# A change to a kernel

A Trainium2 kernel in raw Bass. Each change is traced through the code before it is run; then its result is given, and at the end why.

## The inputs

From the reference program:

~~~python
D_MODEL = 1024
BATCH = 1
SEQ = 512
DEPTH = 2
DEC_BATCH = 8
DEC_SEQ = 4
PAST_LEN = 1024
PAGE_SIZE = 128
N_BRANCH = 4
D_BR = D_MODEL // N_BRANCH
HEAD_DIM = 64
N_HEADS = D_BR // HEAD_DIM
CONV_W = 3
POOL_WINDOWS = (2, 4, 8, 16)
POOL_GROUP = D_BR // len(POOL_WINDOWS)
POOL_CTX = max(POOL_WINDOWS) - 1
RANK_W = D_MODEL // 16
RANK_A = D_MODEL // 16
RANK_G = D_MODEL // 8
D_CONV_IN = 3 * D_BR
D_RWKV_IN = 3 * D_BR + RANK_W + RANK_A + RANK_G
D_POOL_IN = D_BR
D_SB_IN = 3 * D_BR
D_IN = D_CONV_IN + D_RWKV_IN + D_POOL_IN + D_SB_IN
IN_SPLITS = (D_CONV_IN, D_CONV_IN + D_RWKV_IN, D_CONV_IN + D_RWKV_IN + D_POOL_IN)
RWKV_SPLITS = (D_BR, 2 * D_BR, 3 * D_BR, 3 * D_BR + RANK_W, 3 * D_BR + RANK_W + RANK_A)
D_FF = ((8 * D_MODEL // 3 + 127) // 128) * 128
N_MOD = 9
SB_BLOCK = 128
SB_BIAS_INIT = -8.0
EPS = 1e-6
LNX_EPS = 64e-5
kernel_name = 'hybrid_conv_rwkv7_pool_stickbreak_step'
~~~

The reference program's inputs, by name, type and shape:

~~~text
x_prompt: float32 [1, 512, 1024]
x_sample: float32 [8, 4, 1024]
c_prompt: float32 [1, 1024]
c_sample: float32 [8, 1024]
cache_k: float32 [2, 80, 128, 4, 64]
cache_v: float32 [2, 80, 128, 4, 64]
page_table: int32 [8, 8]
state_conv: float32 [2, 8, 2, 256]
state_shift: float32 [2, 8, 1024]
state_wkv: float32 [2, 8, 4, 64, 64]
state_pool: float32 [2, 8, 15, 256]
ada_w: float32 [2, 1024, 9216]
ada_b: float32 [2, 9216]
norm_g: float32 [2, 3, 1024]
w_ffn_up: float32 [2, 2, 1024, 5632]
w_ffn_down: float32 [2, 2, 2816, 1024]
w_in: float32 [2, 1024, 2816]
conv_w: float32 [2, 3, 256]
rwkv_mu: float32 [2, 1024]
rwkv_w0: float32 [2, 256]
rwkv_w2: float32 [2, 64, 256]
rwkv_a0: float32 [2, 256]
rwkv_a2: float32 [2, 64, 256]
rwkv_g2: float32 [2, 128, 256]
rwkv_k_k: float32 [2, 256]
rwkv_k_a: float32 [2, 256]
rwkv_r_k: float32 [2, 256]
rwkv_lnx_g: float32 [2, 256]
rwkv_lnx_b: float32 [2, 256]
pool_w: float32 [2, 4, 64, 64]
pool_scale: float32 [2, 256]
q_norm_g: float32 [2, 64]
k_norm_g: float32 [2, 64]
sb_bias: float32 [2, 4]
w_gate: float32 [2, 4, 1024, 1024]
w_branch: float32 [2, 4, 256, 1024]
w_out: float32 [2, 1024, 1024]
~~~

## The kernel

This version passes the check below. Parts that the changes do not touch are left out, as marked.

~~~python
from contextlib import ExitStack
import numpy as np
import concourse.bass as bass
from concourse import mybir
F32 = mybir.dt.float32
I32 = mybir.dt.int32
ALU = mybir.AluOpType
ACT = mybir.ActivationFunctionType
P = 128
D_MODEL, DEPTH = 1024, 2
KT = D_MODEL // P
TP, NSEQ, TD = 512, 8, 4
TS = NSEQ * TD
T = TP + TS
HALF = T // 2
# ... lines 16 to 21 left out
NIN = D_IN // P
# ... lines 23 to 89 left out
            "M3": (10, 14)}[name][q]
UP_ACT = {"copy": (1, 2), "gate1": (3, 5), "gate2": (4, 6)}
UP_DVE = {"U2": (1, 6), "U3": (2, 8), "third": (3, 9), "c21": (4, 10), "c12": (5, 11), "hid": (7, 12)}
SEG = {0: (0, 0, 512), 1: (1, 0, 384), 2: (2, 0, 256), 3: (1, 384, 128)}
OFF = {kt: 512 * b + c for kt, (b, c, _) in SEG.items()}
BRANCH_ORDER = (2, 0, 3, 1)
BRANCH_ROWS = (4, 0, 6)
FILLS = 48
SPLIT = (2, 10)
PLAIN_FILLS = FILLS - 4 * (SPLIT[1] - SPLIT[0])
# ... lines 100 to 107 stand in the diff
    return f if f < 4 * SPLIT[0] else f - 4 * (SPLIT[1] - SPLIT[0])
ADA_FIRST, ADA_UP = 8, 28
CHUNK = 4
assert ADA_FIRST + ADA_UP == 9 * CHUNK
PAIRS = 10
SINGLE = FT - 2 * PAIRS
QUARTER = HALF // 2
HID_ROOM = (8, 9, 10, 11, 12, 13, 14, 4, 5, 6, 7, 0, 1, 2, 3)
MOD_ORDER = (0, 1, 2, 3, 4, 6, 7, 5, 8)
def chunk_of(l, f, r):
# ... lines 118 to 121 left out
    before = [(a, b, c) for a in range(DEPTH) for b in range(2) for c in range(1, PAIRS + 1)
              if (a, b, c) < (l, f, r) and chunk_of(a, b, c) is not None]
# ... lines 124 to 127 left out
    before = [1 for a in range(DEPTH) for b in range(3) if (a, b) < (l, n) and norm_chunk(a, b) is not None]
# ... lines 129 to 175 left out
def last_part(l, stage, n):
    if stage == "in":
        k = 4 * n + 4
    elif stage == "gate":
# ... lines 180 to 185 left out
    def __init__(self, sem, per_layer, credit=0, unit=1):
        self.sem, self.per_layer, self.credit, self.unit = sem, per_layer, credit, unit
    def upto(self, layer, n):
        return layer * (self.per_layer * self.unit) + (n * self.unit + self.credit)
def build(nc, xT, cT, cst_d, lp_d, pages_d, w_ada, w_up, w_down, w_in, w_gate, w_branch, w_out,
          cache_d, x_kept, o_y, o_k, o_v, o_conv, o_shift, o_wkv, o_pool):
    ctx = ExitStack()
    with ctx:
# ... lines 194 to 199 left out
        proj = sb("proj", [P, NIN, T])
# ... lines 201 to 211 left out
        hid, merged = proj, proj
# ... lines 213 to 284 left out
        r_, k_, v_ = y[:, 2:4, :], proj[:, 16:18, :], proj[:, 18:20, :]
        xt2 = proj[:, 20:22, :]
        kkv, bv = proj[:, 8:10, :], proj[:, 10:12, :]
        gg, bon = proj[:, 12:14, :], proj[:, 14:16, :]
# ... lines 289 to 307 left out
        rtail = sb("rtail", [P, 3 * 256 + 4 + 16])
        sat = rtail[:, 0:256]
        sbd = rtail[:, 256:512].rearrange("p (f n) -> p f n", f=2)
        stmp = rtail[:, 512:768].rearrange("p (f n) -> p f n", f=2)
        pend = rtail[:, 768:772].rearrange("p (f n) -> p f n", f=2)
        pends = rtail[:, 772:788].rearrange("p (f n) -> p f n", f=2)
# ... lines 314 to 322 left out
        side_rooms = (side, proj[:, 14:18, :].rearrange("p a n -> p (a n)")[:, 0:PANEL])
        def front_room(i):
            if i < 2:
                return ws[:, PANEL * i:PANEL * i + PANEL]
            v = y[:, 0:4, :] if i == 7 else proj[:, 4 * i - 8:4 * i - 4, :]
            return v.rearrange("p a n -> p (a n)")[:, 0:PANEL]
        def mod_room(n, k):
# ... lines 330 to 332 left out
            return proj[:, a:a + 4, :].rearrange("p a n -> p (a n)")[:, 0:PANEL]
# ... lines 334 to 343 left out
        gate1, gate2 = gt[:, 0, 0:HALF], gt[:, 0, HALF:T]
        c12, c21 = gt[:, 1, 0:HALF], gt[:, 1, HALF:T]
        in_first, in_second, in_third = last_inner[:, :], masked_room[:, 544:544 + HALF], rtail[:, 512:512 + HALF]
        ps = ctx.enter_context(nc.psum_tensor("ps", [P, 8, 512], F32))
        ahead = ws[:, 1024:2048].rearrange("p (s k m) -> p s k m", s=2, k=4)
        def ahead_sum(i):
            return ahead[:, i] if i < 2 else wsum1[:, i]
        def up_act(engine, l, f, q, name):
            engine.wait_ge(wi_act.sem, wi_act.upto(l, 6 * f + UP_ACT[name][q]))
        def up_dve(engine, l, f, q, name):
# ... lines 354 to 359 stand in the diff
            if i == 2:
                return (tsum[:, t, 0:2, QUARTER:HALF] if t else u[:, 4:6, QUARTER:HALF])
            if t == 0:
                v = stage_out[:, 0:HALF] if i == 3 else rtail[:, HALF * i:HALF * i + HALF]
                return v.rearrange("p (k n) -> p k n", k=2)
            n = 3 * (t - 1) + (0, 1, None, 2)[i]
            v = proj[:, 20 + n // 2, HALF * (n % 2):HALF * (n % 2) + HALF] if n < 4 else \
                u[:, n - 4, HALF:T] if n < 8 else last_inner[:, :]
            return v.rearrange("p (k n) -> p k n", k=2)
        def hid_sum(c, i, k):
            if c == 0 and (i, k) == (3, 3):
# ... lines 371 to 375 left out
            return hid_sums[2][:, 4 * (0, 2, 3, 1)[i] + k, :]
        def split_tok(i, k):
            return mix_tok[:, i, k, :]
        def split_sums(l, g):
            gate, room = (load_number(l, "gate", 2 * g + i) % R for i in range(2))
            a21 = ring[:, gate, 0:4 * 256].rearrange("p (k m) -> p k m", k=4)[:, :, P:256]
            s1, s2, s4 = (ring[:, room, 512 * i:512 * i + 512].rearrange("p (k m) -> p k m", k=4) for i in (1, 2, 3))
            return s1, s2, a21, s4
        def in_out(j, c, hf):
            return proj[:, 2 * IN_ORDER[j] + c, hf * HALF:hf * HALF + HALF]
# ... lines 386 to 392 stand in the diff
            w = ring[:, load_number(l, "in", j) % R, :].rearrange("p (k m) -> p k m", k=KT)
            return w[:, 0:4, 0:P], w[:, 4:8, 0:P], w[:, 0:4, P:256], w[:, 4:8, P:256]
        def in_products(engine, l, j, n):
            engine.wait_ge(is_pe.sem, is_pe.upto(l, 6 * IN_SPLIT.index(j) + n))
        def in_weights(engine, l, j, n):
            engine.wait_ge(is_weights.sem, is_weights.upto(l, 3 * IN_SPLIT.index(j) + n))
        def in_act(engine, l, j, name):
            engine.wait_ge(is_act.sem, is_act.upto(l, len(IN_ACT) * IN_SPLIT.index(j) + IN_ACT[name]))
        def in_dve(engine, l, j, name):
            engine.wait_ge(is_dve.sem, is_dve.upto(l, len(IN_DVE) * IN_SPLIT.index(j) + IN_DVE[name]))
# ... lines 403 to 506 left out
        in_done = signal("proj_halves", 44)
# ... lines 508 to 512 left out
        is_weights = signal("in_weight_sums", 3 * len(IN_SPLIT))
        is_last = signal("in_last_weight_sums", len(IN_SPLIT))
        is_pe = signal("in_products", 6 * len(IN_SPLIT))
        is_act = signal("in_scalar", len(IN_ACT) * len(IN_SPLIT))
        is_dve = signal("in_vector", len(IN_DVE) * len(IN_SPLIT))
# ... lines 518 to 535 left out
        vt_act = signal("v_tokens", 1)
# ... lines 537 to 674 left out
        def _(pool):
            pool.dma_start(pages[:, :], pages_d).then_inc(pages_loaded.sem, 16)
            pool.wait_ge(pages_loaded.sem, 16)
            for l in range(DEPTH):
# ... lines 679 to 686 left out
                def block_sums(stage, place, unit, n):
# ... lines 688 to 692 left out
                    elif stage in ("down0", "down1") and place == 1:
                        pair_pe(pool, l, int(stage[-1]), PAIRS, "4.3")
                    elif l or unit >= 2:
# ... lines 696 to 715 left out
                def first_ahead_sums(f):
# ... lines 717 to 719 left out
                    elif l:
# ... lines 721 to 818 left out
                    pool.wait_ge(x_saved.sem, x_saved.upto(l, 1))
                    pool.wait_ge(up_done.sem, up_done.upto(l, U0[1] + 16))
                    pool.wait_ge(us_done.sem, us_done.upto(l, 2))
                    nc.gpsimd.tensor_tensor(mix_tok[:, 0], b12, b11, ALU.subtract).then_inc(sp_sums.sem, 1)
                    pool.wait_ge(sp_sums.sem, sp_sums.upto(l, 1))
                    nc.gpsimd.tensor_tensor(mix_tok[:, 1], b22, mix_tok[:, 0], ALU.subtract).then_inc(sp_sums.sem, 1)
                    pool.wait_ge(sp_sums.sem, sp_sums.upto(l, 2))
                    nc.gpsimd.tensor_tensor(mix_tok[:, 3], b21, mix_tok[:, 1], ALU.subtract).then_inc(sp_sums.sem, 1)
                    nc.gpsimd.tensor_tensor(mix_tok[:, 2], b22, b12, ALU.subtract).then_inc(sp_sums.sem, 1)
                def in_weight_sums(j):
                    panel_wait(pool, l, "in", j)
# ... lines 830 to 836 stand in the diff
                        in_products(pool, l, 9, 5)
                    nc.gpsimd.tensor_tensor(s1, a21, a22, ALU.add).then_inc(is_weights.sem, 1)
                    in_weights(pool, l, j, 1)
                    nc.gpsimd.tensor_tensor(s2, s1, a11, ALU.subtract).then_inc(is_weights.sem, 1)
                    nc.gpsimd.tensor_tensor(a21, a11, a21, ALU.subtract).then_inc(is_weights.sem, 1)
                def in_last_weight_sum(j):
                    a11, a12, a21, a22 = in_blocks(l, j)
                    in_products(pool, l, j, 3)
                    in_weights(pool, l, j, 2)
                    nc.gpsimd.tensor_tensor(a12, a12, in_rooms(j)[1], ALU.subtract).then_inc(is_last.sem, 1)
# ... lines 847 to 856 left out
                    nc.gpsimd.tensor_tensor(s1, a21, a22, ALU.add).then_inc(sp_weights.sem, 1)
                    pool.wait_ge(sp_weights.sem, sp_weights.upto(l, done + 1))
                    nc.gpsimd.tensor_tensor(s2, s1, a11, ALU.subtract).then_inc(sp_weights.sem, 1)
                    nc.gpsimd.tensor_tensor(s3, a11, a21, ALU.subtract).then_inc(sp_weights.sem, 1)
                    pool.wait_ge(sp_weights.sem, sp_weights.upto(l, done + 2))
                    nc.gpsimd.tensor_tensor(s4, a12, s2, ALU.subtract).then_inc(sp_weights.sem, 1)
                weight_sums(0)
                pool.wait_ge(x_done.sem, x_done.upto(l, 8))
                in_weight_sums(1)
                mix_token_sums()
# ... lines 867 to 873 stand in the diff
                        pool.dma_start(to[a:a + HD, :, :], proj[HD - a:P - a, at:at + 2, 0:TP])\
                            .then_inc(qk_turned.sem, 16)
                cache_loads(4, 16)
                in_weight_sums(7)
                in_weight_sums(8)
                cache_loads(16, 20)
                in_weight_sums(9)
                cache_loads(20, 24)
                in_last_weight_sum(7)
                cache_loads(24, 28)
                in_last_weight_sum(8)
                cache_loads(28, 32)
                in_last_weight_sum(9)
                in_weight_sums(10)
                in_last_weight_sum(10)
# ... lines 889 to 897 left out
        def _(pe_):
# ... lines 899 to 914 left out
            def sum_squares(l, n):
                if n:
                    pe_.wait_ge(dn_act.sem, dn_act.upto(l, 4 * n))
                elif l:
# ... lines 919 to 960 left out
            def ffn(l, f):
# ... lines 962 to 964 left out
                elif l:
# ... lines 966 to 991 left out
                def pair(r):
# ... lines 993 to 1035 left out
                    def five(a):
                        if first:
                            up_dve(pe_, l, f, a, "c12")
# ... lines 1039 to 1041 left out
                    if first:
                        up_dve(pe_, l, f, 1, "c21")
# ... lines 1044 to 1110 left out
                up_dve(pe_, l, f, 0, "U2")
# ... lines 1112 to 1116 left out
                up_dve(pe_, l, f, 0, "U3")
# ... lines 1118 to 1123 left out
                up_dve(pe_, l, f, 1, "U2")
# ... lines 1125 to 1127 left out
                up_dve(pe_, l, f, 1, "U3")
# ... lines 1129 to 1135 left out
            def seven(l, d):
                f, chunks, half_rows = d // 2, SEVEN_CHUNKS[d], (DOWN_K, 4, DOWN_K)[d]
                def free_bank(p, j):
# ... lines 1139 to 1146 left out
                    elif d == 1:
# ... lines 1148 to 1151 left out
                    elif p == 1:
                        pe_.wait_ge(mod_act.sem, mod_act.upto(l, 9 + 2 * (l + 1 < DEPTH) if f else 7))
                    elif j == 0:
                        pe_.wait_ge(mod_done.sem, mod_done.upto(l, 9 + 2 * (l + 1 < DEPTH) if f else 7))
                    elif j in (1, 4):
                        pair_dve(pe_, l, f, PAIRS, "4.7")
                    elif j in (2, 5):
# ... lines 1159 to 1161 left out
                for p in range(4):
                    for c, (k0, n) in enumerate(chunks):
# ... lines 1164 to 1170 left out
                        def tok(half, n0):
                            return lambda k: proj[:, half * half_rows + k0 + k, n0:n0 + HALF]
# ... lines 1173 to 1200 left out
                        elif c == 0:
# ... lines 1202 to 1259 left out
                    tile(3, ring[:, sb, :], P, y, 2, 2).then_inc(part.sem, 1)
            pe_.wait_ge(csil_done.sem, 1)
            for l in range(DEPTH):
                if l == 0:
                    pe_.wait_ge(x_done.sem, x_done.upto(l, 0))
                ffn(l, 0)
                sum_squares(l, 1)
                norm_modulation(l, 1)
                def halves_in(a, b):
                    for n in range(a, b):
# ... lines 1270 to 1276 stand in the diff
                            pe_.wait_ge(us_done.sem, us_done.upto(l, 2))
                        for k in range(KT):
                            if n == 0:
                                wait_u(l, 1, k + 1)
                            m = mm(ps[:, 4 + n % 2, 0:HALF], ring[:, load_number(l, "in", j) % R,
                                                                       k * 256 + c * P:k * 256 + c * P + P],
                                   u[:, k, hf * HALF:hf * HALF + HALF], start=k == 0, stop=k == KT - 1)
                        m.then_inc(part.sem, 1)
                def split_in(j, a, b):
                    A, B, C = IN_BANKS[j]
                    a11, a12, a21, a22 = in_blocks(l, j)
                    s1, s2 = in_rooms(j)
                    def product(bank, w, v, start, frees=False):
                        for k in range(4):
                            m = mm(ps[:, bank, 0:HALF], w[:, k, :], v(k), start=start and k == 0, stop=k == 3, skip=True)
                            if frees and k == 0:
                                m.then_inc(part.sem, 1)
                        return m
                    def tok(k0, n0):
                        return lambda k: u[:, k0 + k, n0:n0 + HALF]
                    def sums(i):
                        return lambda k: mix_tok[:, i, k, :]
                    for n in range(a, b):
                        if n == 0:
                            panel(l, "in", j)
                            pe_.wait_ge(in_done.sem, in_done.upto(l, 4 * j - 4))
                            product(A, a11, tok(0, 0), True).then_inc(is_pe.sem, 1)
                        elif n == 1:
                            in_weights(pe_, l, j, 2)
                            pe_.wait_ge(sp_sums.sem, sp_sums.upto(l, 2))
                            product(B, s2, sums(1), True, True).then_inc(is_pe.sem, 1)
                        elif n == 2:
                            in_act(pe_, l, j, "first")
                            product(A, a12, tok(4, 0), False).then_inc(is_pe.sem, 1)
                        elif n == 3:
                            in_weights(pe_, l, j, 3)
                            pe_.wait_ge(sp_sums.sem, sp_sums.upto(l, 4))
# ... lines 1314 to 1319 stand in the diff
                        elif n == 5:
                            in_dve(pe_, l, j, "U3")
                            product(B, a22, sums(3), False, True).then_inc(is_pe.sem, 1)
                        else:
                            pe_.wait_ge(is_last.sem, is_last.upto(l, IN_SPLIT.index(j) + 1))
                            in_dve(pe_, l, j, "c22")
                            product(C, a12, tok(4, HALF), False).then_inc(part.sem, 1)
                halves_in(0, 4)
                split_in(1, 0, 7)
                turn_modulation(l, norm_chunk(l, 1))
                split_in(2, 0, 7)
                pe_.wait_ge(qk_sq.sem, qk_sq.upto(l, 2))
                pe_.wait_ge(mod_done.sem, mod_done.upto(l, 8))
                for i in range(3):
                    if i:
# ... lines 1335 to 1341 stand in the diff
                for tt in range(4):
                    for ft in range(2):
                        nc.tensor.transpose(ps[:, 2 + tt // 2, (tt % 2) * 256 + ft * P:(tt % 2) * 256 + ft * P + P],
                                            proj[:, P_V + ft, tt * P:tt * P + P], cmat(IDENT))
                for ft in range(2):
# ... lines 1347 to 1353 stand in the diff
                def fill(f, a=0, b=10):
                    g, c, hf = f // 4, f // 2 % 2, f % 2
                    slots = [load_number(l, "gate", 2 * g + i) % R for i in range(2)]
                    cols = slice(hf * HALF, hf * HALF + HALF)
                    for j in range(a, b):
                        gate = j < KT
                        if j in (0, KT) and f % 4 == 0:
                            panel(l, "gate", 2 * g + j // KT)
                        if j == 0:
                            if f == 4 * SPLIT[1]:
# ... lines 1364 to 1379 left out
                def split_fill(g, n):
# ... lines 1381 to 1408 left out
                    elif n == 1:
# ... lines 1410 to 1414 left out
                    elif n == 2:
                        split_act(pe_, l, g, "first")
                        product(4, raw(4, 0), tok(4, 0), False)
                    elif n == 3:
                        pe_.wait_ge(sp_weights.sem, sp_weights.upto(l, ready + 3))
                        pe_.wait_ge(sp_sums.sem, sp_sums.upto(l, 4))
                        split_dve(pe_, l, g, "U2")
# ... lines 1422 to 1428 left out
                    elif n == 4:
                        if not first:
                            split_dve(pe_, l, g - 1, "c12")
                        product(7, weights(s1), sums(0), True)
                    elif n == 5:
                        split_dve(pe_, l, g, "U3")
# ... lines 1435 to 1437 left out
                    elif n == 6:
                        pe_.wait_ge(sp_weights.sem, sp_weights.upto(l, ready + 4))
                        split_dve(pe_, l, g, "c22")
                        product(7, weights(s4), tok(4, HALF), False)
                    else:
                        split_dve(pe_, l, g, "c21")
# ... lines 1444 to 1446 left out
                def scores(h):
# ... lines 1448 to 1451 left out
                    for kt in range(NTT):
# ... lines 1453 to 1455 left out
                        else:
                            m = mm(ps[:, b, c0:c0 + w], proj[own, P_K + ft, kt * P:kt * P + P],
                                   proj[own, P_Q + ft, kt * P:TP])
# ... lines 1459 to 1472 left out
                def new_scores():
                    for n in range(4):
                        m = mm(ps[:, 7, 0:TS], qs[:, n, :], proj[:, P_K + n % 2, TP:T], start=n == 0,
                               stop=n == 3, skip=True)
                    m.then_inc(se_pe.sem, 1)
                def cache_values(turn):
                    odd, hf = turn // 2, turn % 2
                    for j in range(4):
                        pe_.wait_ge(cache_loaded[j].sem, cache_loaded[j].upto(l, 16 + 4 * (turn + 1)))
                    for pg in range(4):
                        for j in range(4):
                            m = mm(ps[group(j), 6, odd * 256:odd * 256 + 256], keyT[:, 4 * hf + pg, group(j)],
                                   cache[:, j, pg, :], start=False, stop=turn == 3 and pg == 3, skip=True)
                            if pg == 3:
                                m.then_inc(cache_used.sem, 1)
# ... lines 1488 to 1494 stand in the diff
                    def within(kt):
                        b, c0, w = SEG[kt]
                        mm(ps[:, b, c0:c0 + w], cmat(TRI), sp[:, OFF[kt]:OFF[kt] + w], start=True, stop=kt == NTT - 1,
                           skip=True)
                    def behind(kt):
                        b, c0, w = SEG[kt]
                        return mm(ps[:, b, c0 + P:c0 + w], cmat(CAUS if kt else ONES),
                                  sp[:, OFF[kt + 1]:OFF[kt + 1] + w - P], start=False, stop=True, skip=True)
                    within(3)
                    within(0)
# ... lines 1505 to 1511 left out
                    halves_in(3 * h + 17, 3 * h + 18)
# ... lines 1513 to 1524 left out
                    if h < NH - 1:
                        halves_in(3 * h + 18, 3 * h + 20)
                halves_in(27, 28)
# ... lines 1528 to 1539 left out
                for turn in range(4):
                    cache_values(turn)
                    if turn < 3:
                        split_in(7 + turn, 0, 7)
                split_in(10, 0, 4)
# ... lines 1545 to 1548 left out
                pe_.wait_ge(in_done.sem, in_done.upto(l, 40))
# ... lines 1550 to 1552 left out
                split_in(10, 4, 7)
                pe_.wait_ge(in_done.sem, in_done.upto(l, 44))
# ... lines 1555 to 1733 left out
                split_dve(pe_, l, SPLIT[1] - 1, "c12")
# ... lines 1735 to 1791 left out
        def _(act):
# ... lines 1793 to 1812 left out
            def seven(l, d):
# ... lines 1814 to 1816 left out
                for p in range(4):
# ... lines 1818 to 1820 left out
                    elif d == 1:
# ... lines 1822 to 1855 left out
            def ffn(l, n):
# ... lines 1857 to 1875 left out
                for q in range(SINGLE):
                    up_pe(act, l, n, q, "M2")
                    act.wait_ge(h_done.sem, h_done.upto(l, n * FT + q))
                    f(gate1, ps[:, 3 * q, 0:HALF], ACT.Silu).then_inc(wi_act.sem, 1)
                    up_dve(act, l, n, q, "c12")
                    f(gate2, c12, ACT.Silu).then_inc(wi_act.sem, 1)
                for r in range(1, PAIRS + 1):
                    pair(r)
                seven(l, 2 * n)
            act.wait_ge(cond_loaded.sem, 16)
            f(csil[:, :, :], csil[:, :, :], ACT.Silu).then_inc(csil_done.sem, 1)
            for l in range(DEPTH):
                own[0] = 0
# ... lines 1889 to 1902 stand in the diff
                    act.wait_ge(in_done.sem, in_done.upto(l, 4 * i + 4))
                    f(sqk[:, 2 * i:2 * i + 2, :], proj[:, P_Q + 2 * i:P_Q + 2 * i + 2, :], ACT.Square)\
                        .then_inc(qk_sq.sem, 1)
                in_copies(2)
                def log_of_sum(i, b):
                    scale, at = (1.0, BIAS + 1) if i < 2 else (1.0 / HD, BIAS)
                    return f(halves(sqk[:, i, :]), pair(b), ACT.Ln, scale=scale, bias=cst[:, at:at + 1])
                act.wait_ge(qk_sum.sem, qk_sum.upto(l, 1))
# ... lines 1911 to 1916 stand in the diff
                f(sqk[:, :, :], sqk[:, :, :], ACT.Exp, scale=-0.5).then_inc(qk_rt.sem, 1)
# ... lines 1918 to 1923 stand in the diff
                def log1p_exp(a, b, ready):
                    link(l, f(b, a, ACT.Abs))
                    link(l, f(b, b, ACT.Exp, scale=-1.0))
                    return f(b, b, ACT.Ln, bias=1.0)
                def split_gates(g, name, v):
                    split_dve(act, l, g, name)
                    f(v, v, ACT.Sigmoid).then_inc(sp_act.sem, 1)
                def gates(a, b):
                    for n in range(a, b):
                        act.wait_ge(part.sem, part.upto(0, PART0[l]["gate"] + 2 * n + 1))
# ... lines 1934 to 1936 left out
                for h in range(NH):
# ... lines 1938 to 1948 left out
                        act.wait_ge(se_dve.sem, se_dve.upto(l, 2))
                        f(bk, zk, ACT.Abs)
                        link(l, f(bn[:, :], zn[:, :], ACT.Abs))
                        f(bk, bk, ACT.Exp, scale=-1.0)
                        link(l, f(bn[:, :], bn[:, :], ACT.Exp, scale=-1.0))
                        f(bk, bk, ACT.Ln, bias=1.0)
                        f(bn[:, :], bn[:, :], ACT.Ln, bias=1.0).then_inc(se_act.sem, 1)
                    if h == 3:
                        act.wait_ge(se_dve.sem, se_dve.upto(l, 3))
                        f(zk, zk, ACT.Exp)
                        f(zn[:, :], zn[:, :], ACT.Exp).then_inc(se_act.sem, 1)
                act.wait_ge(se_pe.sem, se_pe.upto(l, 2))
                f(bk[:, 0:512], ps[:, 6, :], ACT.Copy).then_inc(se_act.sem, 1)
                for j in IN_SPLIT[2:]:
                    in_copies(j)
                act.wait_ge(pool_pe.sem, pool_pe.upto(l, 1))
                for ft in range(2):
                    m = f(halves(y[:, 4 + ft, :]), pair(ft), ACT.Identity, scale=col(PSC + ft))
                m.then_inc(pool_out.sem, 1)
                gates(0, 1)
                act.wait_ge(rp_dve.sem, rp_dve.upto(l, 1))
                f(xt2[0:64, 0, :], xt2[0:64, 0, :], ACT.Tanh).then_inc(rp_act.sem, 1)
                f(xt2[:, 1, :], xt2[:, 1, :], ACT.Sigmoid).then_inc(rp_act.sem, 1)
                gates(1, 2)
                act.wait_ge(so_ready.sem, so_ready.upto(l, 3))
                act.dma_start(o_conv[l], so_conv).then_inc(stored.sem, 16)
                act.dma_start(o_pool[l], so_pool).then_inc(stored.sem, 16)
# ... lines 1976 to 1997 left out
                for tt in range(NTT):
# ... lines 1999 to 2021 left out
                    if tt:
                        split_gates(g0 - 1, "c12", split_second)
# ... lines 2024 to 2033 left out
                    split_gates(g0, "c22", split_third)
                    act.wait_ge(rw_pe.sem, tile_pe(9))
                    copy_two()
                    split_gates(g0, "c21", split_first)
                    split_gates(g0, "c12", split_second)
# ... lines 2039 to 2044 left out
                    split_gates(g0 + 1, "c22", split_third)
                    split_gates(g0 + 1, "c21", split_first)
                split_gates(SPLIT[1] - 1, "c12", split_second)
# ... lines 2048 to 2092 left out
        def _(dve):
# ... lines 2094 to 2099 left out
            def tt_(out, a, b, op):
                return V.tensor_tensor(out, a, b, op)
# ... lines 2102 to 2143 left out
            def hidden_sums(l, n, c, i):
# ... lines 2145 to 2153 left out
                elif i == 1:
                    dve.wait_ge(h_sums.sem, h_sums.upto(l, ready + 1))
                    tt_(sums(1), block(1, HALF), sums(0), SUB).then_inc(h_sums.sem, 1)
                elif i == 2:
# ... lines 2158 to 2229 left out
            def ffn(l, n):
# ... lines 2231 to 2313 left out
                for q in range(SINGLE):
# ... lines 2315 to 2320 left out
                    up_dve(dve, l, n, q, "U3")
                    tt_(third_out, third_out, ps[:, bz, 0:HALF], ADD).then_inc(wi_dve.sem, 1)
                    up_pe(dve, l, n, q, "M4")
                    tt_(c21, up_first[q], ps[:, by, 0:HALF], ADD).then_inc(wi_dve.sem, 1)
                    up_pe(dve, l, n, q, "M3")
                    tt_(c12, second_out, ps[:, bz, 0:HALF], ADD).then_inc(wi_dve.sem, 1)
                    if q == 0:
                        up_dve(dve, l, n, 0, "c12")
                        second(1)
                    up_dve(dve, l, n, q, "c21")
                    up_act(dve, l, n, q, "gate1")
                    tt_(hid[:, q, 0:HALF], gate1, c21, MUL).then_inc(wi_dve.sem, 1)
                    up_act(dve, l, n, q, "gate2")
                    tt_(hid[:, q, HALF:T], gate2, third_out, MUL).then_inc(h_done.sem, 1)
                for r in range(1, PAIRS + 1):
                    pair(r)
                for i in range(4):
                    hidden_sums(l, n, 1, i)
                if n == 0:
                    modulation_factors(l, 7, (1,), (16,))
                for i in range(4):
                    hidden_sums(l, n, 2, i)
                seven(l, 2 * n)
            def pooling(l):
                z = proj[:, P_POOL:P_POOL + 2, :]
                dve.wait_ge(wkv_stored.sem, wkv_stored.upto(l, 0))
                V.memset(pe[:, :, 0:CTX], 0.0)
                V.tensor_copy(pe[:, :, CTX:], z[:, :, 0:TP])
                V.tensor_copy(pes[:, :, :, 0:CTX], lp[:, SPOOL:SPOOL + 2 * NSEQ * CTX].rearrange(
                    "p (f s t) -> p f s t", f=2, s=NSEQ))
                link(l, V.tensor_copy(pes[:, :, :, CTX:], z[:, :, TP:T].rearrange("p f (s t) -> p f s t",
                                                                                  s=NSEQ)))
                V.tensor_copy(so_pool[:, :, 0:CTX], pe[:, :, TP:TP + CTX])
                V.tensor_copy(so_pool[:, :, CTX:].rearrange("p f (s t) -> p f s t", s=NSEQ),
                              pes[:, :, :, TD:TD + CTX]).then_inc(so_ready.sem, 1)
                s2, s4 = window_2, y[:, 0:2, :]
                s8, s16 = masked_room[:, 0:T], rtail[:, 0:512]
                tt_(s2[:, :, 0:526], pe[:, :, 0:526], pe[:, :, 1:527], ADD)
                link(l, tt_(s2s[:, :, :, :], pes[:, :, :, 0:18], pes[:, :, :, 1:19], ADD))
                in_sum(l, 7, "U2")
# ... lines 2361 to 2366 left out
                in_sum(l, 7, "U3")
# ... lines 2368 to 2370 left out
                for ft, po, sp_, ss_, w in groups:
                    r = slice(po, po + 64)
                    if (ft, po) == (1, 0):
                        in_sum(l, 7, "c22")
# ... lines 2375 to 2377 left out
                in_sum(l, 7, "c21")
                link(l, m)
                tt_(pd[:, :, 0:16], fix[:, :, :], pe[:, :, CTX:CTX + 16], SUB).then_inc(pool_in.sem, 1)
                in_sum(l, 7, "c12")
            def conv(l):
                b_, c_, xv = proj[:, 0:2, :], proj[:, 2:4, :], proj[:, 4:6, :]
# ... lines 2384 to 2393 left out
                for tap in range(3):
# ... lines 2395 to 2405 left out
                    if tap == 0:
                        in_sum(l, 8, "U2")
                    if tap == 2:
                        in_sum(l, 8, "U3")
                tt_(y[:, 0:2, :], y[:, 0:2, :], b_, MUL)
                in_sum(l, 8, "c22")
            def qk_norm(l):
                dve.wait_ge(qk_rt.sem, qk_rt.upto(l, 1))
                k, q = proj[:, P_K:P_K + 2, :], proj[:, P_Q:P_Q + 2, :]
# ... lines 2415 to 2446 left out
            def split_second_sum(l, g):
# ... lines 2448 to 2450 left out
                split_add(l, g, "U2", split_second, split_first, 6, 2)
            def split_third_sum(l, g):
                split_add(l, g, "U3", split_third, split_first, 6, 4)
# ... lines 2454 to 2457 left out
            def split_sum_22(l, g):
                split_dve(dve, l, g, "U3")
                split_add(l, g, "c22", split_third, split_third, 7, 5)
            def split_sum_21(l, g):
                split_add(l, g, "c21", split_first, split_first, 6, 6)
# ... lines 2463 to 2466 left out
            def split_sum_12(l, g):
                split_dve(dve, l, g, "U2")
                split_add(l, g, "c12", split_second, split_second, 7, 7)
# ... lines 2470 to 2479 left out
            def evict(l, a, b):
                for n in range(a, b):
                    j, c, hf = in_half(n)
                    dve.wait_ge(part.sem, part.upto(0, PART0[l]["in"] + n + 1))
                    V.tensor_copy(proj[:, 2 * IN_ORDER[j] + c, hf * HALF:hf * HALF + HALF], ps[:, 4 + n % 2, 0:HALF])\
                        .then_inc(in_done.sem, 1)
            def in_sum(l, j, name):
                A, B, C = IN_BANKS[j]
                if name == "U2":
                    if j > IN_SPLIT[0]:
# ... lines 2490 to 2496 stand in the diff
                elif name == "c22":
                    in_products(dve, l, j, 5)
                    in_dve(dve, l, j, "U3")
                    tt_(in_out(j, 1, 1), in_third, ps[:, C, 0:HALF], ADD).then_inc(is_dve.sem, 1)
                elif name == "c21":
                    in_products(dve, l, j, 6)
                    tt_(in_out(j, 1, 0), in_first, ps[:, B, 0:HALF], ADD).then_inc(is_dve.sem, 1)
# ... lines 2504 to 2510 stand in the diff
                    if h:
                        dve.wait_ge(at_dve.sem, at_dve.upto(l, 3 * h))
                    ts(zb[:, :], bank_run(0), col(SBB + h), ADD).then_inc(at_dve.sem, 1)
                def softplus(h):
                    dve.wait_ge(at_act.sem, at_act.upto(l, 3 * h if h else 1))
                    link(l, stt(sp[:, :], zb[:, :], 0.0, sa[:, :], MAX, ADD))
                    for kt in range(NTT):
                        d = sp[:, OFF[kt]:OFF[kt] + P]
                        m = tt_(d, d, cst[:, CAUS:CAUS + P], MUL)
                    m.then_inc(at_dve.sem, 1)
# ... lines 2521 to 2540 left out
                    for t in (2, 1, 0):
                        link(l, tt_(by_key[:, :, t], by_key[:, :, t], by_key[:, :, t + 1], ADD))
                    link(l, V.tensor_reduce(newsum[:, :], by_key[:, :, 0], mybir.AxisListType.X, ADD))
                    link(l, tt_(bk[:, 0:1], bk[:, 0:1], newsum[:, :], ADD))
                def sample_exponents():
                    link(l, V.tensor_tensor_scan(bk, cst[:, ONES:ONES + 1].to_broadcast([P, 1024]), bk, 0.0, MUL, ADD))
                    tt_(zk, zk, bk, SUB)
                    link(l, tt_(zn[:, :], zn[:, :], bn[:, :], SUB))
                    tt_(zn[:, :], zn[:, :], cst[:, NEWN:NEWN + TS], ADD).then_inc(se_dve.sem, 1)
                logits(0)
# ... lines 2551 to 2557 stand in the diff
                        evict(l, 3 * h + 17, 3 * h + 18)
                    if h < NH - 1:
                        logits(h + 1)
                        if h == 2:
                            dve.wait_ge(cache_used.sem, cache_used.upto(l, 16))
                            ts(zk, ps[:, 6:8, :].rearrange("p b n -> p (b n)"), col(SBR), ADD)\
                                .then_inc(se_dve.sem, 1)
                        softplus(h + 1)
                        evict(l, 3 * h + 18, 3 * h + 20)
                        if h == 2:
                            exponents(3)
                            sample_softplus()
                            evict(l, 26, 27)
                            sample_exponents()
                            evict(l, 27, 28)
# ... lines 2573 to 2580 left out
                in_sum(l, 8, "c21")
                in_sum(l, 8, "c12")
                token_shift(l, 2)
                for name in ("U2", "U3", "c22", "c21", "c12"):
                    in_sum(l, 9, name)
# ... lines 2586 to 2591 left out
                in_sum(l, 10, "U2")
                in_sum(l, 10, "U3")
# ... lines 2594 to 2599 left out
                for name in ("c22", "c21", "c12"):
                    in_sum(l, 10, name)
            def token_shift(l, a):
                pr = proj[:, P_RWKV:P_RWKV + 8, :]
                b, xs = a + 2, r_ if a == 0 else proj[:, P_Q + a - 2:P_Q + a, :]
                pv = pr[:, a:b, :]
                prs, xss = (v[:, :, TP:T].rearrange("p f (s t) -> p f s t", s=NSEQ) for v in (pv, xs))
                dve.wait_ge(in_done.sem, in_done.upto(l, 28 + 2 * a + 4))
# ... lines 2608 to 2616 left out
            def rwkv_pre(l):
                token_shift(l, 6)
                dve.wait_ge(rp_dve.sem, rp_dve.upto(l, 1))
                sh = proj[:, P_RWKV:P_RWKV + 8, :]
# ... lines 2621 to 2810 left out
            def gate_sums(l, i):
# ... lines 2812 to 2816 left out
                elif i == 1:
                    dve.wait_ge(g_sums.sem, g_sums.upto(l, 1))
                    tt_(to(1), b22, to(0), SUB).then_inc(g_sums.sem, 1)
                elif i == 2:
# ... lines 2821 to 2895 left out
            for l in range(DEPTH):
# ... lines 2897 to 2899 left out
                if l == 0:
                    dve.wait_ge(mask_loaded.sem, 16)
                dve.wait_ge(lp_rest_loaded.sem, lp_rest_loaded.upto(l, 1))
                norm(l, 1)
                evict(l, 0, 4)
                for name in ("U2", "U3", "c22", "c21", "c12"):
                    in_sum(l, 1, name)
                keep_modulation(l, norm_chunk(l, 1))
                for name in ("U2", "U3", "c22", "c21", "c12"):
                    in_sum(l, 2, name)
# ... lines 2910 to 2918 stand in the diff
                rwkv_sample(l)
                group_norm(l)
                last_gates(l)
                seven(l, 1)
                ffn(l, 1)
                assert own[0] == VEC_LINKS, ("VEC_LINKS", own[0])
def kernel(**a):
    import concourse.bacc as bacc
    from concourse.bass_utils import run_bass_kernel_spmd
    a = {k: np.asarray(v) for k, v in a.items()}
# ... lines 2929 to 3000 left out
~~~

## The check

Each version is built for the chip and then run in the instruction-level simulator with its race detector on. The run must end, and the outputs must be finite and agree with the reference within bounds. A version can fail by a data race, a semaphore race, a deadlock, NaN or inf, wrong values, a read of memory that it has not written, or a refusal by the build. The simulator fills memory that was never written with NaN and refuses most reads of bytes that still belong to an earlier tile.

## Change 1, to the kernel above

~~~diff
--- before.py
+++ after.py
@@ -100,8 +100,8 @@
 SPLIT_PE = {"B00": 1, "B11": 2, "B10": 3}
 SPLIT_ACT = {n: i + 1 for i, n in enumerate(("first", "g11", "g22", "g21", "g12"))}
 SPLIT_DVE = {n: i + 1 for i, n in enumerate(("U2", "U3", "m11", "c22", "c21", "m22", "c12", "m21", "m12"))}
-IN_SPLIT = (1, 2, 7, 8, 9, 10)
-IN_BANKS = {1: (0, 1, 2), 2: (4, 5, 3), 7: (1, 2, 3), 8: (4, 5, 7), 9: (1, 2, 3), 10: (4, 5, 7)}
+IN_SPLIT = (1, 2, 3, 7, 8, 9, 10)
+IN_BANKS = {1: (0, 1, 2), 2: (4, 5, 3), 3: (4, 5, 3), 7: (1, 2, 3), 8: (4, 5, 7), 9: (1, 2, 3), 10: (4, 5, 7)}
 IN_ACT = {"first": 1, "c11": 2}
 IN_DVE = {"U2": 1, "U3": 2, "c22": 3, "c21": 4}
 def plain_fill(f):
@@ -354,6 +354,8 @@
             engine.wait_ge(wi_dve.sem, wi_dve.upto(l, 12 * f + UP_DVE[name][q]))
         def up_pe(engine, l, f, q, name):
             engine.wait_ge(wi_pe.sem, wi_pe.upto(l, 7 * unit_of(f"up{f}", 0) + up_product(q, name)))
+        def in_second_room(j):
+            return rtail[:, 0:HALF] if j == 3 else in_second
         def inner_room(v, i):
             return v[:, i // 2, 0, i % 2]
         def inner_tok(t, i):
@@ -386,7 +388,7 @@
         def in_rooms(j):
             if j == 10:
                 return in_s1, in_s2
-            v = proj[:, 14:16, :] if j == 9 else y[:, {1: 0, 2: 2, 7: 2, 8: 4}[j]:, :][:, 0:2]
+            v = proj[:, 14:16, :] if j == 9 else y[:, {1: 0, 2: 2, 3: 4, 7: 2, 8: 4}[j]:, :][:, 0:2]
             v = v.rearrange("p a n -> p (a n)")[:, 0:1024].rearrange("p (s k m) -> p s k m", s=2, k=4)
             return v[:, 0], v[:, 1]
         def in_blocks(l, j):
@@ -830,7 +832,7 @@
                     a11, a12, a21, a22 = in_blocks(l, j)
                     s1, s2 = in_rooms(j)
                     if j == 7:
-                        pool.wait_ge(in_done.sem, in_done.upto(l, 12))
+                        pool.wait_ge(in_done.sem, in_done.upto(l, 16))
                     elif j == 9:
                         pool.wait_ge(se_dve.sem, se_dve.upto(l, 3))
                     elif j == 10:
@@ -867,7 +869,9 @@
                 in_last_weight_sum(1)
                 in_weight_sums(2)
                 in_last_weight_sum(2)
+                in_weight_sums(3)
                 cache_loads(0, 4)
+                in_last_weight_sum(3)
                 for to, at, ready in ((k_turned, P_K, kn_ready), (q_turned, P_Q, qp_done)):
                     pool.wait_ge(ready.sem, ready.upto(l, 1))
                     for a in (0, HD):
@@ -1270,7 +1274,9 @@
                         j, c, hf = in_half(n)
                         if n % 4 == 0:
                             panel(l, "in", j)
-                        if n >= 2:
+                        if n == 16:
+                            in_act(pe_, l, 3, "c11")
+                        elif n >= 2:
                             pe_.wait_ge(in_done.sem, in_done.upto(l, n - 1))
                         if n == 2:
                             wait_u(l, 1, 16)
@@ -1314,6 +1320,8 @@
                             in_dve(pe_, l, j, "U2")
                             product(B, a21, sums(2), False, True).then_inc(is_pe.sem, 1)
                         elif n == 4:
+                            if j == 3:
+                                pe_.wait_ge(vt_act.sem, vt_act.upto(l, 1))
                             if j == 7:
                                 pe_.wait_ge(at_act.sem, at_act.upto(l, 12))
                             product(C, s1, sums(0), True).then_inc(is_pe.sem, 1)
@@ -1335,7 +1343,7 @@
                         pe_.wait_ge(in_done.sem, in_done.upto(l, 12))
                     m = tile((0, 1, 3)[i], cmat(BLK), 0, sqk, i, 1)
                 m.then_inc(qk_sum.sem, 1)
-                halves_in(12, 13)
+                split_in(3, 0, 2)
                 pe_.wait_ge(qk_ms.sem, qk_ms.upto(l, 1))
                 tile(0, cmat(BLK), 0, sqk, 3, 1).then_inc(qk_sum.sem, 1)
                 pe_.wait_ge(in_done.sem, in_done.upto(l, 12))
@@ -1347,7 +1355,7 @@
                     m = nc.tensor.transpose(ps[0:TS, 6, ft * P:ft * P + P], proj[:, P_V + ft, TP:T],
                                             cmat(IDENT))
                 m.then_inc(vt_pe.sem, 1)
-                halves_in(13, 15)
+                split_in(3, 2, 5)
                 pe_.wait_ge(vt_act.sem, vt_act.upto(l, 1))
                 pe_.wait_ge(kn_ready.sem, kn_ready.upto(l, 1))
                 pe_.wait_ge(qp_done.sem, qp_done.upto(l, 1))
@@ -1488,7 +1496,8 @@
                 scores(0)
                 new_scores()
                 cache_scores(0)
-                halves_in(15, 17)
+                split_in(3, 5, 7)
+                halves_in(16, 17)
                 for h in range(NH):
                     po = HD * (h % 2)
                     pe_.wait_ge(at_dve.sem, at_dve.upto(l, 3 * h + 2))
@@ -1889,14 +1898,18 @@
                 ffn(l, 0)
                 norm(l, 1)
                 copy_modulation(l, norm_chunk(l, 1), norm_used, norm_number(l, 1, CHUNK - 1))
-                def in_copies(j):
+                def in_first_copy(j):
                     before = IN_SPLIT.index(j) - 1
                     in_products(act, l, j, 1)
                     if before >= 0:
                         in_dve(act, l, IN_SPLIT[before], "c21")
                     f(in_first, ps[:, IN_BANKS[j][0], 0:HALF], ACT.Copy).then_inc(is_act.sem, 1)
+                def in_second_copy(j):
                     in_products(act, l, j, 3)
                     f(in_out(j, 0, 0), ps[:, IN_BANKS[j][0], 0:HALF], ACT.Copy).then_inc(is_act.sem, 1)
+                def in_copies(j):
+                    in_first_copy(j)
+                    in_second_copy(j)
                 for i in range(2):
                     if i:
                         in_copies(1)
@@ -1911,6 +1924,7 @@
                 log_of_sum(0, 0)
                 log_of_sum(1, 1)
                 log_of_sum(2, 3).then_inc(qk_ms.sem, 1)
+                in_first_copy(3)
                 act.wait_ge(qk_sum.sem, qk_sum.upto(l, 2))
                 log_of_sum(3, 0).then_inc(qk_ms.sem, 1)
                 act.wait_ge(qk_ms.sem, qk_ms.upto(l, 2))
@@ -1918,6 +1932,7 @@
                 act.wait_ge(vt_pe.sem, vt_pe.upto(l, 1))
                 f(vtok[:, 0:4, :], ps[:, 2:4, :], ACT.Copy)
                 f(vtok[0:TS, 4, :], ps[0:TS, 6, 0:256], ACT.Copy).then_inc(vt_act.sem, 1)
+                in_second_copy(3)
                 act.wait_ge(kn_ready.sem, kn_ready.upto(l, 1))
                 act.dma_start(o_k[l], proj[:, P_K:P_K + 2, :]).then_inc(kv_stored.sem, 16)
                 act.dma_start(o_v[l], proj[:, P_V:P_V + 2, :]).then_inc(kv_stored.sem, 16)
@@ -2490,7 +2505,7 @@
                         dve.wait_ge(in_done.sem, in_done.upto(l, 4 * j))
                     in_act(dve, l, j, "first")
                     in_products(dve, l, j, 2)
-                    tt_(in_second, in_first, ps[:, B, 0:HALF], ADD).then_inc(is_dve.sem, 1)
+                    tt_(in_second_room(j), in_first, ps[:, B, 0:HALF], ADD).then_inc(is_dve.sem, 1)
                 elif name == "U3":
                     in_products(dve, l, j, 4)
                     tt_(in_third, in_first, ps[:, B, 0:HALF], ADD).then_inc(is_dve.sem, 1)
@@ -2504,7 +2519,7 @@
                 else:
                     in_act(dve, l, j, "c11")
                     dve.wait_ge(part.sem, part.upto(0, PART0[l]["in"] + 4 * j + 4))
-                    tt_(in_out(j, 0, 1), in_second, ps[:, C, 0:HALF], ADD).then_inc(in_done.sem, 4)
+                    tt_(in_out(j, 0, 1), in_second_room(j), ps[:, C, 0:HALF], ADD).then_inc(in_done.sem, 4)
             def attention(l):
                 def logits(h):
                     dve.wait_ge(at_pe.sem, at_pe.upto(l, 3 * h if h else 1))
@@ -2551,7 +2566,9 @@
                 dve.wait_ge(se_pe.sem, se_pe.upto(l, 1))
                 ts(zn[:, :], ps[:, 7, 0:TS], col(SBR), ADD).then_inc(se_dve.sem, 1)
                 softplus(0)
-                evict(l, 15, 17)
+                in_sum(l, 3, "c21")
+                in_sum(l, 3, "c12")
+                evict(l, 16, 17)
                 for h in range(NH):
                     if h < NH - 1:
                         exponents(h)
@@ -2910,9 +2927,10 @@
                 modulation_factors(l, 8, (2,), ())
                 dve.wait_ge(stored.sem, stored.upto(l, 0))
                 V.memset(qs[:, :, :], 0.0)
-                evict(l, 12, 13)
+                in_sum(l, 3, "U2")
                 qk_norm(l)
-                evict(l, 13, 15)
+                in_sum(l, 3, "U3")
+                in_sum(l, 3, "c22")
                 attention(l)
                 rwkv_pre(l)
                 rwkv_tiles(l)
~~~

### Trace

1. Hunks in order.
- IN_SPLIT gains 3 at index 2; IN_BANKS[3] = (4, 5, 3). Signals sized by `len(IN_SPLIT)` grow: is_weights 21, is_last 7, is_pe 42, is_act 14, is_dve 28 per layer.
- `in_second_room`: panel 3 uses rtail[:, 0:272].
- in_rooms(3) = y[:, 4:6].
- Pool: panel 7 waits in_done 16 instead of 12. Pool adds `in_weight_sums(3)` and `in_last_weight_sum(3)`.
- PE: half 16 waits is_act "c11" of panel 3; product n=4 of panel 3 waits vt_act. `halves_in(12, 13)`, `(13, 15)` and `(15, 17)` become split_in(3) in three pieces plus halves_in(16, 17).
- ScalarE: in_copies is cut into two functions; first(3) sits after qk_ms, second(3) after vt_act.
- DVE: U2 and c12 use the room function; the evictions of 12 to 15 become in_sum(3, ...) calls.

2. Product counts for panel 3 (base 6*2 = 12 on is_pe). n=0 gives 1, n=1 gives 2, and so on to n=5 giving 6; n=6 increments part. `frees` adds part at n=1, 3 and 5, so part rises by 4 for the panel, just as four halves did. Eviction of n=16 still waits PART0 + 17. in_done gains 4 from c12, so it reaches 16. These counts agree.

3. Can the three PE pieces hang? n=0 waits in_done 8, already met. n=1 needs two weight sums, which Pool issues after last(2) and before cache_loads(0, 4). n=2 needs is_act 2*2+1 = 5: ScalarE makes it right after the qk_ms logs, which need only qk_sum 1, already issued by PE. n=3 needs U2, which DVE does before qk_norm. n=4 needs vt_act, which depends on the earlier vt_pe. n=5 follows scores(0) and needs U3, which DVE issues before attention. n=6 needs c22, also before attention, and is_last 3, which needs product 3. DVE's c21 comes after softplus(0), whose scores PE issued before n=5. No cycle appears in the printed lines.

4. Banks in that stretch. A = 4 and B = 5 were panel 2's; PE's `in_done.upto(l, 12)` before the later tiles shows panel 2 drained. C = 3 is the transposes' bank, and n=4 waits vt_act, after ScalarE's read of `ps[:, 2:4, :]`. Scores use banks 0 to 2 by SEG. Half 16 goes to bank 4 and waits c11, the last reader of A. Half 17 goes to bank 5 and waits in_done 16, which c12 raises after c21 on DVE's queue and after U3. Bank reuse holds here.

5. Rooms. Panel 3's sums in y[:, 4:6] are reused by panel 8; Pool's panel 7 now waits in_done 16, so PE has finished reading them. rtail[:, 0:272] is written at U2 and last read at c12 after softplus(0). Whether a left-out line touches rtail in between cannot be seen. Operands are plain fp32 SBUF and PSUM on DVE and SBUF on Pool, so they are legal.

6. Every use of IN_SPLIT by position must be re-examined. `before = IN_SPLIT.index(j) - 1`: for 3 it is index 1, panel 2; for 7 it is index 2, panel 3. `if j > IN_SPLIT[0]` is unchanged. ScalarE has one more use, later in the layer, after `f(bk[:, 0:512], ps[:, 6, :], ACT.Copy)`:
`for j in IN_SPLIT[2:]:` / `in_copies(j)`.
Before, the slice was (7, 8, 9, 10). Now it is (3, 7, 8, 9, 10). Is the line changed? The last ScalarE hunk goes 1918 to 1932, net offset +15, and the next hunk is 2490 to 2505, offset +15. Nothing between is altered, so in_copies(3) runs a second time.

7. The effect on is_act in layer 0. Panel 1 makes 2, panel 2 makes 4, the deliberate copies of panel 3 make 6. The repeated in_copies(3) waits is_pe 13 and is_dve 8 and then is_pe 15, all long met, so it does not block. Its first copy raises is_act to 7 and its second to 8. The real first copy of panel 7 only raises it to 9.

8. Who waits for 7? in_act(7, "first") is 2*3+1 = 7. PE at split_in(7), n=2: `in_act(pe_, l, j, "first")`, then `product(A, a12, tok(4, 0), False)` into bank 1. It passes on the stray increment. The real `f(in_first, ps[:, 1, 0:HALF], ACT.Copy)` needs is_pe 6*3+1 = 19 and runs later on ScalarE. PE issues n=1 and then n=2 with no wait on that copy, so an accumulating write to bank 1 and a ScalarE read of bank 1 are unordered. The Trainium skill's PSUM page says two engines on one bank and quadrant at once collide and that nothing arbitrates.

9. DVE's U2 for panel 7 also waits for 7, then reads in_first. It needs product 2 as well, but that does not order it after the ScalarE copy of panel 7. The read of last_inner races with the real copy's write, and stale data may be summed. The c11 wait (8) of panel 7 is likewise met by the stray second copy.

10. The stray copies themselves. They read bank 4, which by now held plain halves up to n=26, and write `in_out(3, 0, 0)` in proj, overwriting panel 3's first quarter with another half's values. IN_ORDER is not printed, but this is a finished projection whose consumer would get wrong data. So values are wrong even if timing were kind. Every later panel's is_act waits are two increments early too, and layer 1 starts with 16 where upto assumes 14.

11. Does anything stop this sooner? The left-out `signal` helper may check totals, but the printed lines show no such check; VEC_LINKS counts only DVE links. Nothing before the ScalarE loop fails in the printed lines, and no wait is left without enough increments, since is_act only has too many.

12. Weighing. Met first should be the unordered accesses around panel 7: PE's second product in bank 1, or DVE's read of in_first, against ScalarE's first copy, released by the stray increment. Wrong values would follow if the detector stayed silent, and rank below. A hang is unlikely. The forecast is a data race.

Verdict before the run: it fails with a data race (chance of passing: 3 in 100).

### Result

The version failed with a data race.

~~~text
RaceCondition: Single-core race (core 0)
READ(proj) without proper synchronization with prior op WRITE(proj) which is Activation instruction #162, but this READ is only synchronized with Activation instructions through #160.
Prior Instruction I-20368 : ACT Activation wait:S[in_products]>=15 out=[dt.float32@proj_set+3264:[[11968, 128], [1, 272]]] in=[dt.float32@ps_set+2048:[[4096, 128], [1, 272]], 0, 1, 0] func=ActivationFunctionType.Copy  update:S[in_scalar]++1
Current Instruction I-22992 : DVE TensorCopy out=[dt.float32@ws_set+5235:[[10760, 128], [527, 2], [1, 512]]] in=[dt.float32@proj_set+3264:[[11968, 128], [544, 2], [1, 512]]] 
~~~

## Trying a fix

Steps 6 and 10 found this: `for j in IN_SPLIT[2:]:` repeats panel 3. ACT #162 (in_products>=15 = 12 + 3, ps_set+2048 = bank 4) rewrites proj_set+3264, plane 6, while `pooling` likely copies it in I-22992. The repair must start that slice at panel 7.

~~~diff
--- before.py
+++ after.py
@@ -1975,5 +1975,5 @@
                 act.wait_ge(se_pe.sem, se_pe.upto(l, 2))
                 f(bk[:, 0:512], ps[:, 6, :], ACT.Copy).then_inc(se_act.sem, 1)
-                for j in IN_SPLIT[2:]:
+                for j in IN_SPLIT[3:]:
                     in_copies(j)
                 act.wait_ge(pool_pe.sem, pool_pe.upto(l, 1))
~~~

Panel 3 is copied once, so nothing rewrites plane 6 after c12, and is_act gains 14 per layer, as `upto` assumes; the "first" and c11 waits of panel 7 again count its own copies. The remaining risk is a fault hidden behind the first: a left-out use of rtail or y while panel 3 holds it, later panels, or layer 1. The run came as far as the read in `pooling`, past panel 3 in layer 0, so a pass is likely. Chance of passing: 88 in 100.

The patched version passed the check.

The run confirms that `IN_SPLIT[3:]` suffices in the simulator; the patched version was not run on a chip. It is a cure: it removes the repeated copies and adds no wait. Nothing of the change is given up, since the deliberate `in_first_copy(3)` and `in_second_copy(3)` remain, and the printed code shows no other place to mend. The forecast's concern about left-out uses of `rtail` or `y` brought no failure. Its "nothing rewrites plane 6 after c12" says too much: layer 1 writes that plane again with its own panel 3. What the patch removes is the stray write that no wait ordered against pooling's read.

## Why change 1 failed

A slice by position names other panels once an entry goes in at or before its start, and a count semaphore cannot tell a repeated increment from the next panel's own. Before the change the slice began at 7 and DVE itself evicted halves 12 to 15, so `in_copies` never ran for panel 3. On a chip the stray write could land before pooling's read, and panel 7's waits pass early.

The trace in hindsight. Step 6 decided it by finding the unchanged slice. Step 10 named the overwritten quarter of `proj` but left its reader open: `z` in `pooling`. Its "values are wrong even if timing were kind" claims too much, because that write and that read are unordered, and a read that came first would still get the right quarter.

Step 12 forecast the right kind of failure, but "Met first should be the unordered accesses around panel 7" is false: the reported race is between the stray copy and pooling's copy, which DVE issues before `in_sum(l, 7, "U2")`. The panel 7 races of steps 8 and 9 follow from the surplus count; they were not reported, and the patched version passed.

Step 5 left the `rtail` lines unseen; the patched version passed in the simulator with that room unchanged.

To carry over. When an entry is inserted into a tuple that also orders work and numbers semaphore counts, check every slice and position taken from it, including in lines the diff leaves alone, and check that each entry raises its semaphores exactly as often as `upto` assumes.
